# Hybrid depthwise-conv and chunk-gated MLP layer, prompt plus decode

A Trainium2 kernel in Tile, and a series of changes to it. Each change is traced through the code, then its result is given.

The kernel normalises 1,032 token rows, transposes them into three `hx` groups of `GW` = 344 columns, and multiplies them by 48 input weight blocks, each split into `wh` and `wl` float32r parts, accumulating in "bank" tiles of PSUM. `evac` turns each step's three banks into gates, convolution inputs or chunk values. Deferred convolution and layer-norm work sits in the `fill` queue, which `pump` releases between matmuls by comparing estimated tensor-engine and vector-engine times. The output phase runs 48 steps over the 16 `w_out` blocks, for three groups and two halves, adds the residual in `yt`, and applies the final RMS norm. Most SBUF tiles share 16 "u" slots, PSUM tiles share eight "bank" slots, and tracked reads and writes of the tiles order the engines.

## The reference

~~~python
import jax, jax.numpy as jnp
from jax import lax
import numpy as np
D_MODEL = 1024
BATCH = 1
SEQ = 1024
DEPTH = 1
DEC_BATCH = 8
DEC_SEQ = 1
PAST_LEN = 8192
PAGE_SIZE = 128
EXPAND = 2
D_MIX = EXPAND * D_MODEL
W_A = D_MIX // 2
W_B = D_MIX - W_A
CONV_WIDTH = 31
B_HEADS = 8
B_HEAD_DIM = W_B // B_HEADS
CHUNK = 128
D_IN = 3 * W_A + 3 * W_B
EPS = 1e-6
kernel_name = "hybrid_conv_chunkgmlp_decode_step"
def _rmsnorm(x, g):
    xf = x.astype(jnp.float32)
    y = xf * lax.rsqrt(jnp.mean(xf * xf, axis=-1, keepdims=True) + EPS)
    return (y * g.astype(jnp.float32)).astype(x.dtype)
def _layernorm(x, g, b):
    xf = x.astype(jnp.float32)
    mu = jnp.mean(xf, axis=-1, keepdims=True)
    var = jnp.mean(jnp.square(xf - mu), axis=-1, keepdims=True)
    y = (xf - mu) * lax.rsqrt(var + EPS)
    return (y * g.astype(jnp.float32) + b.astype(jnp.float32)).astype(x.dtype)
def _depthwise_conv_valid(x_padded, w, b):
    c = x_padded.shape[-1]
    out = lax.conv_general_dilated(
        x_padded, w[:, None, :].astype(x_padded.dtype), window_strides=(1,), padding="VALID",
        dimension_numbers=("NWC", "WIO", "NWC"), feature_group_count=c)
    return out + b
def _spatial_gate(v, w_s, b_s):
    L = v.shape[2]
    mask = jnp.tril(jnp.ones((L, L), dtype=bool))
    ws = jnp.where(mask[None], w_s[:, :L, :L], jnp.zeros((), w_s.dtype))
    out = jnp.einsum("hts,ncshd->ncthd", ws, v)
    return out + jnp.transpose(b_s[:, :L])[None, None, :, :, None]
def _layer(x, conv_buf, chunk_len, norm_g, w_in, conv_w, conv_b, a_ln_g, a_ln_b,
           b_ln_g, b_ln_b, w_s, b_s, w_out):
    n, t, _ = x.shape
    h = _rmsnorm(x, norm_g)
    z = h @ w_in
    a_val, a_gl, a_gate, b_u, b_v, b_gate = jnp.split(
        z, [W_A, 2 * W_A, 3 * W_A, 3 * W_A + W_B, 3 * W_A + 2 * W_B], axis=-1)
    a_in = a_val * jax.nn.sigmoid(a_gl)
    a_seq = jnp.concatenate([conv_buf, a_in], axis=1)
    a_conv = _depthwise_conv_valid(a_seq, conv_w, conv_b)
    a_out = jax.nn.silu(_layernorm(a_conv, a_ln_g, a_ln_b)) * jax.nn.silu(a_gate)
    new_buf = a_seq[:, -(CONV_WIDTH - 1):]
    vn = _layernorm(b_v, b_ln_g, b_ln_b)
    vc = vn.reshape(n, t // chunk_len, chunk_len, B_HEADS, B_HEAD_DIM)
    gated = _spatial_gate(vc, w_s, b_s).reshape(n, t, W_B)
    b_out = b_u * gated * jax.nn.silu(b_gate)
    y = x + jnp.concatenate([a_out, b_out], axis=-1) @ w_out
    return y, new_buf, b_v[:, -chunk_len:]
def setup_inputs(seed: int = 0) -> dict:
    key = jax.random.key(seed)
    ks = jax.random.split(key, 16)
    f32 = jnp.float32
    x_prompt = jax.random.normal(ks[0], (BATCH, SEQ, D_MODEL), f32)
    x_sample = jax.random.normal(ks[1], (DEC_BATCH, DEC_SEQ, D_MODEL), f32)
    state_conv = 0.5 * jax.random.normal(ks[2], (DEPTH, DEC_BATCH, CONV_WIDTH - 1, W_A), f32)
    norm_g = 1.0 + 0.01 * jax.random.normal(ks[3], (DEPTH, D_MODEL), f32)
    w_in = jax.random.normal(ks[4], (DEPTH, D_MODEL, D_IN), f32) * D_MODEL ** -0.5
    conv_w = jax.random.normal(ks[5], (DEPTH, CONV_WIDTH, W_A), f32) * CONV_WIDTH ** -0.5
    conv_b = 0.01 * jax.random.normal(ks[6], (DEPTH, W_A), f32)
    a_ln_g = 1.0 + 0.01 * jax.random.normal(ks[7], (DEPTH, W_A), f32)
    a_ln_b = 0.01 * jax.random.normal(ks[8], (DEPTH, W_A), f32)
    b_ln_g = 1.0 + 0.01 * jax.random.normal(ks[9], (DEPTH, W_B), f32)
    b_ln_b = 0.01 * jax.random.normal(ks[10], (DEPTH, W_B), f32)
    w_s = jax.random.normal(ks[11], (DEPTH, B_HEADS, CHUNK, CHUNK), f32) * CHUNK ** -0.5
    b_s = 1.0 + 0.01 * jax.random.normal(ks[12], (DEPTH, B_HEADS, CHUNK), f32)
    w_out = jax.random.normal(ks[13], (DEPTH, D_MIX, D_MODEL), f32) * (0.5 * D_MIX ** -0.5)
    final_g = 1.0 + 0.01 * jax.random.normal(ks[14], (D_MODEL,), f32)
    return {"x_prompt": x_prompt, "x_sample": x_sample, "state_conv": state_conv,
            "norm_g": norm_g, "w_in": w_in, "conv_w": conv_w, "conv_b": conv_b,
            "a_ln_g": a_ln_g, "a_ln_b": a_ln_b, "b_ln_g": b_ln_g, "b_ln_b": b_ln_b,
            "w_s": w_s, "b_s": b_s, "w_out": w_out, "final_g": final_g}
def reference(x_prompt, x_sample, state_conv, norm_g, w_in, conv_w, conv_b, a_ln_g, a_ln_b,
              b_ln_g, b_ln_b, w_s, b_s, w_out, final_g):
    hp = x_prompt
    hs = x_sample
    conv_p, conv_s, v_p, v_s = [], [], [], []
    for l in range(DEPTH):
        params = (norm_g[l], w_in[l], conv_w[l], conv_b[l], a_ln_g[l], a_ln_b[l],
                  b_ln_g[l], b_ln_b[l], w_s[l], b_s[l], w_out[l])
        zero_buf = jnp.zeros((hp.shape[0], CONV_WIDTH - 1, W_A), hp.dtype)
        hp, cb_p, vr_p = _layer(hp, zero_buf, CHUNK, *params)
        hs, cb_s, vr_s = _layer(hs, state_conv[l].astype(hs.dtype), hs.shape[1], *params)
        conv_p.append(cb_p)
        conv_s.append(cb_s)
        v_p.append(vr_p)
        v_s.append(vr_s)
    y_prompt = _rmsnorm(hp, final_g)
    y_sample = _rmsnorm(hs, final_g)
    conv_state_prompt = jnp.stack(conv_p, axis=0)
    conv_state_sample = jnp.stack(conv_s, axis=0)
    chunk_v_prompt = jnp.stack(v_p, axis=0)
    chunk_v_sample = jnp.stack(v_s, axis=0)
    return (y_prompt, y_sample, conv_state_prompt, conv_state_sample, chunk_v_prompt, chunk_v_sample)
_first_inputs = setup_inputs
def setup_inputs(seed=0):
    import zlib
    import numpy as np
    out = dict(_first_inputs(seed))
    spreads = {}
    factors = {}
    for name, (base, spread) in spreads.items():
        noise = np.random.default_rng([zlib.crc32(name.encode()), seed]).standard_normal(out[name].shape)
        drawn = base * np.exp(spread * noise) if base else spread * noise
        out[name] = __import__('jax').numpy.asarray(drawn.astype(out[name].dtype))
    for name, factor in factors.items():
        out[name] = (out[name] * factor).astype(out[name].dtype)
    return out
_narrow_inputs = setup_inputs
def setup_inputs(seed=0):
    out = dict(_narrow_inputs(seed))
    wider = {'norm_g': 6.33,
     'conv_b': 12.0,
     'a_ln_g': 12.0,
     'a_ln_b': 12.0,
     'b_ln_g': 12.0,
     'b_ln_b': 12.0,
     'b_s': 12.0,
     'final_g': 6.44}
    for name, times in wider.items():
        mean = out[name].mean()
        out[name] = (mean + times * (out[name] - mean)).astype(out[name].dtype)
    return out
_drawn_inputs = setup_inputs
def setup_inputs(seed=0):
    import zlib
    import numpy as np
    out = dict(_drawn_inputs(seed))
    spreads = {}
    factors = {'a_ln_g': 3.144, 'a_ln_b': 3.979, 'b_ln_g': 3.311, 'b_ln_b': 3.472}
    for name, (base, spread) in spreads.items():
        noise = np.random.default_rng([zlib.crc32(name.encode()), seed]).standard_normal(out[name].shape)
        drawn = base * np.exp(spread * noise) if base else spread * noise
        out[name] = __import__('jax').numpy.asarray(drawn.astype(out[name].dtype))
    for name, factor in factors.items():
        out[name] = (out[name] * factor).astype(out[name].dtype)
    return out
~~~

## The kernel

This version passes the check below.

~~~python
from collections import deque
from contextlib import ExitStack
import concourse.bass as bass
import concourse.tile as tile
from concourse import mybir
from concourse._compat import with_exitstack
from concourse.masks import make_identity
F32 = mybir.dt.float32
F32R = mybir.dt.float32r
AF = mybir.ActivationFunctionType
ALU = mybir.AluOpType
D = 1024
NP_ = 1024
NS = 8
NT = NP_ + NS
KT = 8
NG = 3
GW = NT // NG
WD = (128, 128, GW - 256)
CW = 31
H = CW - 1
EPS = 1e-6
UB = 4256
@with_exitstack
def body(ctx, tc, x_p, x_s, xT, w_in, w_out, state, stateT, conv_w, vecs, norm_g, wsT, w00, b_s,
         yT, cs_p, cs_s, cv_p, cv_s):
    nc = tc.nc
    cpool = ctx.enter_context(tc.tile_pool(name="cpool", bufs=1))
    pool = ctx.enter_context(tc.tile_pool(name="pool", bufs=1))
    psp = ctx.enter_context(tc.tile_pool(name="psp", bufs=8, space=bass.MemoryType.PSUM))
    def U(shape, name, dt=F32):
        return pool.tile(shape, dt, tag="u", name=name, bufs=16)
    def BIG(shape, name, dt=F32):
        return pool.tile(shape, dt, tag="big", name=name, bufs=9)
    def HW(name):
        return pool.tile([128, KT, 2, GW], F32R, tag="hw", name=name, bufs=3)
    def MS(name):
        return psp.tile([128, 512], F32, tag="bank", name=name)
    def ZP(name):
        return [MS(f"{name}_{g}") for g in range(NG)]
    def C(shape, name, dt=F32):
        return cpool.tile(shape, dt, name=name)
    V = nc.vector
    A = nc.scalar
    T = nc.tensor
    G = nc.gpsimd
    ident = C([128, 128], "ident")
    make_identity(nc, ident)
    ones_m = C([128, 128], "ones_m")
    G.memset(ones_m, 1.0 / D)
    nhalf = C([128, 16], "nhalf")
    G.memset(nhalf, -0.5)
    vec = C([128, 7, 8], "vec")
    cw = C([128, 8, CW], "cw")
    w00t = C([8, 8], "w00t")
    dW = C([8, 8, 8], "dW")
    csmp = C([128, 8, 8], "csmp")
    small = C([128, 40], "small")
    st6 = C([128, 8, 4, 6], "st6")
    st6s = C([8, 2, 6], "st6s")
    mv = C([128, 9, 2], "mv")
    rs = C([128, 3, 9], "rs")
    CB, AG, AB, BG, BB, NGC, FG = range(7)
    est = {"pe": 0.0, "dve": 0.0}
    def dve(c):
        est["dve"] = max(est["dve"], est["pe"]) + c
    fill = deque()
    def pump(margin=1.0):
        while fill and est["dve"] < est["pe"] + margin:
            kind, cost, fn = fill[0]
            if kind == "pe" and margin < 1e8 and est["pe"] < est["dve"] + 1.5:
                return
            fill.popleft()
            fn()
            if kind == "pe":
                est["pe"] += cost
            else:
                dve(cost)
    steps = []
    a_k = [("gl", "val")]
    def pair(k):
        steps.extend([("gl", k), ("val", k)])
    def bpair(h):
        steps.extend([("bg", h), ("bu", h)])
    pair(0)
    for q in range(4):
        steps.extend([("v", 2 * q), ("v", 2 * q + 1)])
        pair(q + 1)
    bpair(0); pair(5); bpair(1); pair(6); bpair(2); pair(7)
    for h in range(3, 8):
        bpair(h)
    steps.extend(("ag", k) for k in range(8))
    N_IN = len(steps)
    steps.extend(("o", (g, half, nt)) for g in range(NG) for half in (1, 0) for nt in range(8))
    base = {"val": 0, "gl": 8, "ag": 16, "bu": 24, "v": 32, "bg": 40}
    NST = len(steps)
    wr, wh, wl = {}, {}, {}
    def load_w(s):
        if s < NST:
            kind, k = steps[s]
            wr[s] = U([128, KT * 128], f"wr{s}")
            src = w_out[k[1], k[2]] if kind == "o" else w_in[base[kind] + k]
            nc.sync.dma_start(wr[s], src.rearrange("p k n -> p (k n)"))
    def split_w(s):
        if s < NST:
            r = wr.pop(s)
            wh[s] = U([128, KT * 128], f"wh{s}", F32R)
            A.activation(wh[s], r, AF.Copy)
            wl[s] = U([128, KT * 128], f"wl{s}", F32R)
            V.tensor_tensor(out=wl[s], in0=r, in1=wh[s], op=ALU.subtract)
            dve(1.15)
    hx = [HW(f"hx{g}") for g in range(NG)]
    xt = {}
    def load_x(i):
        g, c = divmod(i, 3)
        n = WD[c]
        r = g * GW + 128 * c
        xt[i] = U([n, D], f"x{i}")
        if i < 8:
            nc.sync.dma_start(xt[i], x_p[r:r + n, :])
        else:
            nc.sync.dma_start(xt[i][:n - NS, :], x_p[r:, :])
            nc.sync.dma_start(xt[i][n - NS:, :], x_s)
    def rstd_x(i):
        n = WD[i % 3]
        junk = U([n, D], f"xj{i}")
        A.activation(junk, xt[i], AF.Square, accum_out=small[:n, i:i + 1])
        V.tensor_scalar(out=small[:n, 10 + i:11 + i], in0=small[:n, i:i + 1], scalar1=1.0 / D,
                        scalar2=EPS, op0=ALU.mult, op1=ALU.add)
        G.tensor_tensor(out=small[:n, 20 + i:21 + i], in0=small[:n, 10 + i:11 + i],
                        in1=nhalf[:n, :1], op=ALU.pow)
        return small[:n, 20 + i:21 + i]
    def norm_x(i):
        n = WD[i % 3]
        r = rstd_x(i)
        V.scalar_tensor_tensor(out=xt[i], in0=xt[i], scalar=r, in1=gbc[:n], op0=ALU.mult, op1=ALU.mult)
    def trans_x(i):
        g, c = divmod(i, 3)
        n = WD[c]
        o = 128 * c
        x = xt.pop(i)
        for q in range(2):
            p = MS(f"xp{i}_{q}")
            pv = p.rearrange("p (k t) -> p k t", k=4)
            for k in range(4):
                kk = 4 * q + k
                T.transpose(pv[:, k, :n], x[:, kk * 128:(kk + 1) * 128], ident[:n, :n])
            est["pe"] += 0.43
            hv = hx[g][:, 4 * q:4 * q + 4, 0, o:o + n]
            A.activation(hv, pv[:, :, :n], AF.Copy)
            V.tensor_tensor(out=hx[g][:, 4 * q:4 * q + 4, 1, o:o + n], in0=pv[:, :, :n], in1=hv,
                            op=ALU.subtract)
    zp = {}
    def mm(s, kts, groups, out=None):
        for kt in kts:
            cs = slice(kt * 128, kt * 128 + 128)
            for (w, e, first, last) in ((wh[s], 0, kt == 0, False), (wh[s], 1, False, False),
                                        (wl[s], 0, False, kt == KT - 1)):
                for g in groups:
                    T.matmul(zp[s][g][:, :GW], lhsT=w[:, cs], rhs=hx[g][:, kt, e, :],
                             start=first, stop=last)
                    est["pe"] += 0.1434
    def done_mm(s):
        wh.pop(s)
        wl.pop(s)
    sig, apad, cc, bg_t, t2, sgt = {}, {}, {}, {}, {}, {}
    vn = {}
    mixb = {}
    vsm = U([NS, D], "vsm")
    cst = U([H + NS, D], "cst")
    Ssum = [None]
    def get_c(k):
        if k // 2 not in cc:
            cc[k // 2] = BIG([128, 2, NT], f"c{k // 2}")
        return cc[k // 2][:, k % 2, :]
    def conv_items(k):
        ap = apad[k]
        st = {}
        def start():
            c = get_c(k)
            st["c"] = c
            st["b"] = U([128, NP_], f"accb{k}")
            A.activation(c[:, :NP_], ap[:, 0:NP_], AF.Identity, scale=cw[:, k, 0:1],
                         bias=vec[:, CB, k:k + 1])
            A.activation(st["b"], ap[:, 1:1 + NP_], AF.Copy, scale=cw[:, k, 1:2])
            V.scalar_tensor_tensor(out=c[:, NP_:], in0=ap[:, H + NP_:H + NT], scalar=cw[:, k, H:CW],
                                   in1=csmp[:, k, :], op0=ALU.mult, op1=ALU.add)
        fill.append(("dve", 0.1, start))
        def tap(j):
            def f():
                o = st["c"][:, :NP_] if j % 2 == 0 else st["b"]
                V.scalar_tensor_tensor(out=o, in0=ap[:, j:j + NP_], scalar=cw[:, k, j:j + 1],
                                       in1=o, op0=ALU.mult, op1=ALU.add)
            return f
        for j in range(2, CW):
            fill.append(("dve", 1.2, tap(j)))
        def fin():
            c = st["c"]
            V.tensor_tensor(out=c[:, :NP_], in0=c[:, :NP_], in1=st["b"], op=ALU.add)
            apad.pop(k)
        fill.append(("dve", 1.15, fin))
        def acc():
            if k == 0:
                return
            if k == 1:
                Ssum[0] = U([128, NT], "ssum")
                V.tensor_tensor(out=Ssum[0], in0=get_c(0), in1=get_c(1), op=ALU.add)
            else:
                V.tensor_tensor(out=Ssum[0], in0=Ssum[0], in1=get_c(k), op=ALU.add)
        fill.append(("dve", 1.15 if k else 0.0, acc))
    ln = {}
    def ln_items():
        def mean():
            ln["m"] = U([128, NT], "lnmean")
            for g in range(NG):
                p = MS(f"lnm{g}")
                T.matmul(p[:, :GW], lhsT=ones_m, rhs=Ssum[0][:, g * GW:(g + 1) * GW], start=True, stop=True)
                A.activation(ln["m"][:, g * GW:(g + 1) * GW], p[:, :GW], AF.Copy)
            ln["q"] = U([128, NT], "lnq")
        fill.append(("pe", 1.8, mean))
        def cen(k):
            def f():
                c = get_c(k)
                V.tensor_tensor(out=c, in0=c, in1=ln["m"], op=ALU.subtract)
                if k == 0:
                    A.activation(ln["q"], c, AF.Square)
                else:
                    ln["s", k] = U([128, NT], f"lns{k}")
                    A.activation(ln["s", k], c, AF.Square)
            return f
        def qacc(k):
            def f():
                V.tensor_tensor(out=ln["q"], in0=ln["q"], in1=ln.pop(("s", k)), op=ALU.add)
            return f
        for k in range(8):
            fill.append(("dve", 1.15, cen(k)))
            if k >= 2:
                fill.append(("dve", 1.15, qacc(k - 1)))
        fill.append(("dve", 1.15, qacc(7)))
        def var():
            p = MS("lnv")
            for c in range(9):
                n = 128 if c < 8 else NS
                T.matmul(p[:n, c:c + 1], lhsT=ln["q"][:, 128 * c:128 * c + n], rhs=ones_m[:, :1],
                         start=True, stop=True)
            V.tensor_scalar(out=rs[:, 0, :8], in0=p[:, :8], scalar1=EPS, scalar2=None, op0=ALU.add)
            V.tensor_scalar(out=rs[:NS, 0, 8:9], in0=p[:NS, 8:9], scalar1=EPS, scalar2=None, op0=ALU.add)
            G.tensor_tensor(out=rs[:, 1, :8], in0=rs[:, 0, :8], in1=nhalf[:, :8], op=ALU.pow)
            G.tensor_tensor(out=rs[:NS, 1, 8:9], in0=rs[:NS, 0, 8:9], in1=nhalf[:NS, :1], op=ALU.pow)
            est["dve"] = max(est["dve"], est["pe"]) + 4.0
        fill.append(("pe", 2.0, var))
        def bc():
            ln["r"] = U([128, NT], "lnr")
            for q in range(3):
                p = MS(f"lnb{q}")
                w = 512 if q < 2 else NS
                for c in range(4 * q, min(4 * q + 4, 9)):
                    n = 128 if c < 8 else NS
                    o = 128 * (c - 4 * q)
                    T.matmul(p[:, o:o + n], lhsT=rs[:n, 1, c:c + 1].to_broadcast([n, 128]),
                             rhs=ident[:n, :n], start=True, stop=True)
                A.activation(ln["r"][:, 512 * q:512 * q + w], p[:, :w], AF.Copy)
            est["dve"] = max(est["dve"], est["pe"]) + 2.5
        fill.append(("pe", 2.0, bc))
        def nrm(k):
            def f():
                c = get_c(k)
                V.tensor_tensor(out=c, in0=c, in1=ln["r"], op=ALU.mult)
                A.activation(c, c, AF.Silu, scale=vec[:, AG, k:k + 1], bias=vec[:, AB, k:k + 1])
                ln["a", k] = True
            return f
        for k in range(8):
            fill.append(("dve", 1.15, nrm(k)))
    def v_transposes(k, vt):
        j, e = divmod(k, 2)
        if e == 0:
            vn[j] = BIG([128, 8, 256], f"vn{j}")
        def part(q):
            def f():
                p = MS(f"vp{k}_{q}")
                if q < 2:
                    pv = p.rearrange("p (c d) -> p c d", c=4)
                    for c in range(4):
                        t0 = 128 * (4 * q + c)
                        T.transpose(pv[:, c, :], vt[:, t0:t0 + 128], ident)
                    A.activation(vn[j][:, 4 * q:4 * q + 4, 128 * e:128 * e + 128], pv, AF.Copy)
                else:
                    T.transpose(p[:NS, :128], vt[:, NP_:], ident)
                    A.activation(vsm[:, 128 * k:128 * k + 128], p[:NS, :128], AF.Copy)
                est["pe"] += 0.44
            return f
        return [part(0), part(1), part(2)]
    def v_stats(j):
        nc.sync.dma_start(cv_p[:, 256 * j:256 * j + 256], vn[j][:, 7, :])
        for c in range(8):
            V.bn_stats(st6[:, c, j, :], vn[j][:, c, :])
        dve(8 * 0.35)
    def v_aggr():
        nc.sync.dma_start(cv_s, vsm)
        for c in range(8):
            V.bn_aggr(mv[:, c, :], st6[:, c, :, :])
        for q in range(2):
            V.bn_stats(st6s[:, q, :], vsm[:, 512 * q:512 * q + 512])
        V.bn_aggr(mv[:NS, 8, :], st6s)
        dve(4.0)
        for (n, a, b) in ((128, 0, 8), (NS, 8, 9)):
            V.tensor_scalar(out=rs[:n, 0, a:b], in0=mv[:n, a:b, 1], scalar1=EPS, scalar2=None, op0=ALU.add)
            G.tensor_tensor(out=rs[:n, 1, a:b], in0=rs[:n, 0, a:b], in1=nhalf[:n, :b - a], op=ALU.pow)
        for (n, a, b) in ((128, 0, 8), (NS, 8, 9)):
            V.scalar_tensor_tensor(out=rs[:n, 2, a:b], in0=mv[:n, a:b, 0], scalar=-1.0, in1=rs[:n, 1, a:b],
                                   op0=ALU.mult, op1=ALU.mult)
    def v_norm(j, queue):
        def one(c):
            return lambda: A.activation(vn[j][:, c, :], vn[j][:, c, :], AF.Identity, scale=rs[:, 1, c:c + 1],
                                        bias=rs[:, 2, c:c + 1])
        queue.extend(one(c) for c in range(8))
        if j == 0:
            queue.append(lambda: A.activation(vsm, vsm, AF.Identity, scale=rs[:NS, 1, 8:9], bias=rs[:NS, 2, 8:9]))
    def gate_head(h):
        j, e = divmod(h, 2)
        t = U([128, NT], f"t2_{h}")
        t2[h] = t
        def part(q):
            def f():
                p = MS(f"gp{h}_{q}")
                if q < 2:
                    pv = p.rearrange("p (c d) -> p c d", c=4)
                    for c in range(4):
                        T.matmul(pv[:, c, :], lhsT=vn[j][:, 4 * q + c, 128 * e:128 * e + 128],
                                 rhs=wst[:, h, :], start=True, stop=True)
                    V.scalar_tensor_tensor(
                        out=t[:, 512 * q:512 * q + 512].rearrange("p (c d) -> p c d", c=4), in0=pv,
                        scalar=vec[:, BG, h:h + 1], in1=cg[:, h:h + 1, :].to_broadcast([128, 4, 128]),
                        op0=ALU.mult, op1=ALU.add)
                    dve(0.65)
                    est["pe"] += 0.87
                else:
                    T.matmul(p[:, :NS], lhsT=vsm[:, 128 * h:128 * h + 128], rhs=dW[:, h, :],
                             start=True, stop=True)
                    V.scalar_tensor_tensor(
                        out=t[:, NP_:], in0=p[:, :NS], scalar=vec[:, BG, h:h + 1],
                        in1=cg[:, h, 0:1].to_broadcast([128, NS]), op0=ALU.mult, op1=ALU.add)
                    dve(0.15)
                    est["pe"] += 0.22
            return f
        return [part(0), part(1), part(2)]
    def evac(s):
        kind, k = steps[s]
        z = [b[:, :GW] for b in zp.pop(s)]
        def act(t, func):
            for g in range(NG):
                A.activation(t[:, g * GW:(g + 1) * GW], z[g], func)
        def mul(out, t):
            for g in range(NG):
                V.tensor_tensor(out=out[:, g * GW:(g + 1) * GW], in0=z[g], in1=t[:, g * GW:(g + 1) * GW], op=ALU.mult)
            dve(1.3)
        if kind == "gl":
            sig[k] = U([128, NT], f"sig{k}")
            act(sig[k], AF.Sigmoid)
            return []
        if kind == "val":
            ap = U([128, H + NT], f"apad{k}")
            apad[k] = ap
            V.memset(ap[:, :H], 0.0)
            mul(ap[:, H:], sig.pop(k))
            conv_items(k)
            if k == 7:
                ln_items()
            def tr():
                p = MS(f"cp{k}")
                T.transpose(p[:H + NS, :128], ap[:, NP_:NP_ + H + NS], ident)
                A.activation(cst[:, 128 * k:128 * k + 128], p[:H + NS, :128], AF.Copy)
                est["pe"] += 0.11
                if k == 7:
                    nc.sync.dma_start(cs_p, cst[:H, :])
                    nc.sync.dma_start(cs_s[:, H - 1, :], cst[H:, :])
            return [tr]
        if kind == "v":
            vt = U([128, NT], f"vt{k}")
            act(vt, AF.Copy)
            out = v_transposes(k, vt)
            if k % 2:
                out.append(lambda: v_stats(k // 2))
            if k == 7:
                out.append(v_aggr)
            return out
        if kind == "bg":
            bg_t[k] = U([128, NT], f"sgb{k}")
            act(bg_t[k], AF.Silu)
            return gate_head(k)
        if kind == "bu":
            g = bg_t.pop(k)
            mul(g, g)
            if k % 2 == 0:
                mixb[k // 2] = BIG([128, 2, NT], f"mb{k // 2}")
            V.tensor_tensor(out=mixb[k // 2][:, k % 2, :], in0=g, in1=t2.pop(k), op=ALU.mult)
            dve(1.15)
            return []
        if kind == "ag":
            sgt[k] = U([128, NT], f"sga{k}")
            act(sgt[k], AF.Silu)
            def fin():
                c = get_c(k)
                V.tensor_tensor(out=c, in0=c, in1=sgt.pop(k), op=ALU.mult)
            fill.append(("dve", 1.15, fin))
            return []
    m_ = {}
    yt = {}
    osq = {}
    po = {}
    def mixsrc(half, kt):
        return (mixb if half else cc)[kt // 2][:, kt % 2, :]
    def prep_m(g, half, kt):
        if kt == 0:
            m_[g, half] = HW(f"m{g}_{half}")
        m = m_[g, half]
        src = mixsrc(half, kt)[:, g * GW:(g + 1) * GW]
        A.activation(m[:, kt, 0, :], src, AF.Copy)
        V.tensor_tensor(out=m[:, kt, 1, :], in0=src, in1=m[:, kt, 0, :], op=ALU.subtract)
        dve(0.45)
    def mmo(s, kts):
        _, (g, half, nt) = steps[s]
        m = m_[g, half]
        z = po[g, nt]
        for kt in kts:
            cs = slice(kt * 128, kt * 128 + 128)
            for (w, e) in ((wh[s], 0), (wh[s], 1), (wl[s], 0)):
                T.matmul(z, lhsT=w[:, cs], rhs=m[:, kt, e, :], start=(half == 1 and kt == 0 and e == 0 and w is wh[s]),
                         stop=(half == 0 and kt == KT - 1 and w is wl[s]))
                est["pe"] += 0.1434
    def load_xr(g):
        for q in range(3):
            n = 3 if q < 2 else 2
            yt[g, q] = U([128, 3, GW], f"yt{g}_{q}")
            nc.sync.dma_start(yt[g, q][:, :n, :],
                              xT[384 * q:384 * q + 128 * n, g * GW:(g + 1) * GW].rearrange("(t p) s -> p t s", p=128))
    def evac_o(g, nt):
        y = yt[g, nt // 3][:, nt % 3, :]
        V.tensor_tensor(out=y, in0=po.pop((g, nt)), in1=y, op=ALU.add)
        t = U([128, GW], f"os{g}_{nt}")
        A.activation(t, y, AF.Square)
        if nt == 0:
            osq[g] = t
        elif nt < 7:
            V.tensor_tensor(out=osq[g], in0=osq[g], in1=t, op=ALU.add)
        else:
            osq[g, 7] = t
        dve(0.9)
    CH = ((0, 128), (128, 128), (256, GW - 256))
    def stat_o(g):
        p = MS(f"ov{g}")
        for c, (o, n) in enumerate(CH):
            T.matmul(p[:n, c:c + 1], lhsT=osq[g][:, o:o + n], rhs=ones_m[:, :1], start=True, stop=False)
            T.matmul(p[:n, c:c + 1], lhsT=osq[g, 7][:, o:o + n], rhs=ones_m[:, :1], start=False, stop=True)
        V.tensor_scalar(out=rs[:, 0, 0:2], in0=p[:, 0:2], scalar1=EPS, scalar2=None, op0=ALU.add)
        V.tensor_scalar(out=rs[:CH[2][1], 0, 2:3], in0=p[:CH[2][1], 2:3], scalar1=EPS, scalar2=None, op0=ALU.add)
        G.tensor_tensor(out=rs[:, 1, 0:3], in0=rs[:, 0, 0:3], in1=nhalf[:, :3], op=ALU.pow)
    def norm_o(g):
        p = MS(f"ob{g}")
        for c, (o, n) in enumerate(CH):
            T.matmul(p[:, o:o + n], lhsT=rs[:n, 1, c:c + 1].to_broadcast([n, 128]), rhs=ident[:n, :n],
                     start=True, stop=True)
        for nt in range(8):
            y = yt[g, nt // 3][:, nt % 3, :]
            V.scalar_tensor_tensor(out=y, in0=y, scalar=vec[:, FG, nt:nt + 1], in1=p[:, :GW], op0=ALU.mult,
                                   op1=ALU.mult)
            def put(nt=nt, y=y):
                nc.sync.dma_start(yT[128 * nt:128 * nt + 128, g * GW:(g + 1) * GW], y)
            if g < 2:
                outq.append(put)
            else:
                put()
        dve(4.0)
    outq = deque()
    with tc.manual_schedule():
        load_x(0)
        grow = U([1, D], "grow")
        nc.sync.dma_start(grow, norm_g)
        load_x(1)
        load_x(2)
        load_w(0)
        nc.sync.dma_start(vec, vecs)
        load_x(3)
        load_w(1)
        load_x(4)
        load_x(5)
        load_x(6)
        nc.sync.dma_start(cw, conv_w)
        gbc = U([128, D], "gbc")
        dg = U([128, 3, 128], "dg")
        pg = [MS(f"gb{q}") for q in range(2)]
        for q in range(2):
            T.matmul(pg[q], lhsT=ones_m[:1, :], rhs=grow[:, 512 * q:512 * q + 512], start=True, stop=True)
        for i in range(3):
            r = rstd_x(i)
            n = WD[i]
            V.tensor_scalar(out=dg[:n, i, :n], in0=ident[:n, :n], scalar1=r, scalar2=None, op0=ALU.mult)
            if i < 2:
                A.activation(gbc[:, 512 * i:512 * i + 512], pg[i], AF.Copy, scale=float(D))
        split_w(0)
        def t0(kt):
            p = MS(f"xd{kt}")
            for i in range(3):
                n = WD[i]
                T.matmul(p[:, 128 * i:128 * i + n], lhsT=xt[i][:, 128 * kt:128 * kt + 128], rhs=dg[:n, i, :n],
                         start=True, stop=True)
            est["pe"] += 0.65
            A.activation(hx[0][:, kt, 0, :], p[:, :GW], AF.Copy, scale=vec[:, NGC, kt:kt + 1])
            V.scalar_tensor_tensor(out=hx[0][:, kt, 1, :], in0=p[:, :GW], scalar=vec[:, NGC, kt:kt + 1],
                                   in1=hx[0][:, kt, 0, :], op0=ALU.mult, op1=ALU.subtract)
        for kt in range(3):
            t0(kt)
        norm_x(3)
        zp[0] = ZP("zp0")
        for kt in range(3, 8):
            t0(kt)
            mm(0, [kt - 3], [0])
            if kt == 4:
                split_w(1)
            if kt == 6:
                norm_x(4)
        mm(0, [5, 6, 7], [0])
        norm_x(5)
        trans_x(3)
        load_x(7)
        zp[1] = [MS("zp1_0")]
        mm(1, range(0, 4), [0])
        trans_x(4)
        load_x(8)
        mm(1, range(4, 8), [0])
        trans_x(5)
        load_w(2)
        norm_x(6)
        zp[1] += [MS("zp1_1"), MS("zp1_2")]
        mm(0, range(0, 4), [1])
        trans_x(6)
        norm_x(7)
        mm(0, range(4, 8), [1])
        trans_x(7)
        norm_x(8)
        mm(1, range(0, 4), [1])
        trans_x(8)
        split_w(2)
        load_w(3)
        mm(1, range(4, 8), [1])
        mm(0, range(0, 8), [2])
        evac(0)
        done_mm(0)
        wst = U([128, 8, 128], "wst")
        nc.sync.dma_start(wst, wsT)
        nc.sync.dma_start(w00t, w00.to_broadcast([8, 8]))
        bsb = U([128, 8, 128], "bsb")
        nc.sync.dma_start(bsb, b_s.to_broadcast([128, 8, 128]))
        stt = BIG([128, 8, 8, H], "stt")
        nc.sync.dma_start(stt, stateT)
        mm(1, range(0, 8), [2])
        G.affine_select(out=wst, in_=wst, pattern=[[0, 8], [1, 128]], compare_op=ALU.is_ge, fill=0.0,
                        base=0, channel_multiplier=-1)
        V.tensor_tensor(out=stt, in0=stt, in1=cw[:, :, None, :H].to_broadcast([128, 8, 8, H]), op=ALU.mult)
        V.tensor_reduce(out=csmp, in_=stt, axis=mybir.AxisListType.X, op=ALU.add)
        V.tensor_tensor(out=csmp, in0=csmp, in1=vec[:, CB, :, None].to_broadcast([128, 8, 8]), op=ALU.add)
        V.tensor_tensor(out=dW, in0=ident[:8, None, :8].to_broadcast([8, 8, 8]),
                        in1=w00t[:, :, None].to_broadcast([8, 8, 8]), op=ALU.mult)
        dve(5.0)
        nc.sync.dma_start(cs_s[:, :H - 1, :], state[:, 1:, :])
        cg = U([128, 8, 128], "cg")
        def make_c():
            for q in range(2):
                p = MS(f"rsum{q}")
                T.matmul(p, lhsT=ones_m, rhs=wst[:, 4 * q:4 * q + 4, :], start=True, stop=True)
                est["pe"] += 0.86
                for e in range(4):
                    h = 4 * q + e
                    V.tensor_scalar(out=cg[:, h, :], in0=p[:, 128 * e:128 * e + 128],
                                    scalar1=vec[:, BB, h:h + 1], scalar2=float(D), op0=ALU.mult, op1=ALU.mult)
            V.tensor_tensor(out=cg, in0=cg, in1=bsb, op=ALU.add)
            dve(3.0)
        afill = deque()
        for s in range(2, N_IN):
            zp[s] = ZP(f"zp{s}")
            last = s == N_IN - 1
            if not last:
                mm(s, [0], range(NG))
            else:
                mm(s, range(0, 4), [0])
            work = list(evac(s - 1))
            done_mm(s - 1)
            if s == 2:
                work.append(make_c)
            load_w(s + 2)
            split_w(s + 1)
            if last:
                load_w(s + 3)
            pump()
            if last:
                mm(s, range(4, 8), [0])
                for kt in range(8):
                    prep_m(0, 1, kt)
                for g in (1, 2):
                    mm(s, range(0, 4), [g])
                    pump()
                    mm(s, range(4, 8), [g])
                    pump()
                continue
            mm(s, [1], range(NG))
            pump()
            mm(s, [2], range(NG))
            pump()
            for i, kt in enumerate(range(3, 8)):
                if i < len(work):
                    work[i]()
                for _ in range(2):
                    if afill:
                        afill.popleft()()
                pump()
                mm(s, [kt], range(NG))
                pump()
            if steps[s] == ("gl", 4):
                for j in range(4):
                    v_norm(j, afill)
        evac(N_IN - 1)
        done_mm(N_IN - 1)
        for kt in range(8):
            fill.append(("dve", 0.0, lambda kt=kt: prep_m(0, 0, kt)))
        pend = None
        for s in range(N_IN, NST):
            _, (g, half, nt) = steps[s]
            if half == 1:
                po[g, nt] = MS(f"po{g}_{nt}")[:, :GW]
            mmo(s, range(0, 2))
            if s > N_IN:
                done_mm(s - 1)
            if pend:
                evac_o(*pend)
                pend = None
            load_w(s + 3)
            split_w(s + 1)
            if half == 1 and nt == 1:
                load_xr(g)
            elif outq:
                outq.popleft()()
            if half == 0 and nt == 0:
                m_.pop((g, 1))
            mmo(s, range(2, 5))
            pump(8.0)
            if half == 1:
                if g > 0 and nt == 1:
                    stat_o(g - 1)
                if g > 0 and nt == 3:
                    norm_o(g - 1)
                if g > 0:
                    prep_m(g, 0, nt)
                elif nt == 7:
                    pump(1e9)
            elif g < 2:
                prep_m(g + 1, 1, nt)
            mmo(s, range(5, 8))
            pump(8.0)
            if half == 0:
                pend = (g, nt)
        evac_o(*pend)
        stat_o(2)
        norm_o(2)
_INS = ["x_p", "x_s", "xT", "w_in", "w_out", "state", "stateT", "conv_w", "vecs", "norm_g", "wsT", "w00", "b_s"]
_OUTS = [("yT", (1024, 1032)), ("cs_p", (30, 1024)), ("cs_s", (8, 30, 1024)), ("cv_p", (128, 1024)),
         ("cv_s", (8, 1024))]
def kernel(x_prompt, x_sample, state_conv, norm_g, w_in, conv_w, conv_b, a_ln_g, a_ln_b, b_ln_g, b_ln_b,
           w_s, b_s, w_out, final_g):
    import numpy as np
    import concourse.bacc as bacc
    from concourse.bass_utils import run_bass_kernel_spmd
    def col(v):
        return np.asarray(v).reshape(8, 128).T
    xp = np.asarray(x_prompt)[0]
    xs = np.asarray(x_sample)[:, 0, :]
    st = np.asarray(state_conv)[0]
    ws = np.asarray(w_s)[0]
    arr = {
        "x_p": xp,
        "x_s": xs,
        "xT": np.concatenate([xp, xs], axis=0).T,
        "w_in": np.asarray(w_in)[0].reshape(8, 128, 48, 128).transpose(2, 1, 0, 3),
        "w_out": np.asarray(w_out)[0].reshape(2, 8, 128, 8, 128).transpose(0, 3, 2, 1, 4),
        "state": st,
        "stateT": st.transpose(2, 0, 1).reshape(8, 128, 8, 30).transpose(1, 0, 2, 3),
        "conv_w": np.asarray(conv_w)[0].T.reshape(8, 128, 31).transpose(1, 0, 2),
        "vecs": np.stack([col(v) for v in (conv_b, a_ln_g, a_ln_b, b_ln_g, b_ln_b, norm_g, final_g)], axis=1),
        "norm_g": np.asarray(norm_g).reshape(1, 1024),
        "wsT": ws.transpose(2, 0, 1),
        "w00": ws[:, 0, 0].reshape(1, 8),
        "b_s": np.asarray(b_s).reshape(1, 8, 128),
    }
    arr = {k: np.ascontiguousarray(v) for k, v in arr.items()}
    nc = bacc.Bacc("TRN2", target_bir_lowering=False, num_devices=1)
    args = [nc.dram_tensor(n, arr[n].shape, mybir.dt.from_np(arr[n].dtype), kind="ExternalInput").ap() for n in _INS]
    args += [nc.dram_tensor(n, s, F32, kind="ExternalOutput").ap() for n, s in _OUTS]
    with tile.TileContext(nc) as tc:
        body(tc, *args)
    r = run_bass_kernel_spmd(nc, [arr], core_ids=[0]).results[0]
    y = np.ascontiguousarray(r["yT"].T)
    return (y[:1024].reshape(1, 1024, 1024), y[1024:].reshape(8, 1, 1024),
            r["cs_p"].reshape(1, 1, 30, 1024), r["cs_s"].reshape(1, 8, 30, 1024),
            r["cv_p"].reshape(1, 1, 128, 1024), r["cv_s"].reshape(1, 8, 1, 1024))
~~~

## The check

Each version is built for the chip and then run in the instruction-level simulator with its race detector on. The run must end, and the outputs must be finite and agree with the reference within bounds. A version can fail by a data race (a PSUM bank conflict among them), a semaphore race, a deadlock, NaN or inf, wrong values, a read of memory that it has not written, or a refusal by the build. The simulator fills memory that was never written with NaN and refuses most reads of bytes that still belong to an earlier tile. Tile gives a tile its slot at its first write; tiles of one tag take their slots in the order in which the code first writes them, while other ready work may be reordered; a deadlock over slots is found when the kernel is built.

## Change 1, to the kernel above

~~~diff
--- before.py
+++ after.py
@@ -20,6 +20,8 @@
 CW = 31
 H = CW - 1
 EPS = 1e-6
+WARM = 14
+LAG = 2
 UB = 4256
 @with_exitstack
 def body(ctx, tc, x_p, x_s, xT, w_in, w_out, state, stateT, conv_w, vecs, norm_g, wsT, w00, b_s,
@@ -123,7 +125,7 @@
             nc.sync.dma_start(xt[i][n - NS:, :], x_s)
     def rstd_x(i):
         n = WD[i % 3]
-        junk = U([n, D], f"xj{i}")
+        junk = U([n, D], f"xj{i}") if i < 3 else xjunk[:n]
         A.activation(junk, xt[i], AF.Square, accum_out=small[:n, i:i + 1])
         V.tensor_scalar(out=small[:n, 10 + i:11 + i], in0=small[:n, i:i + 1], scalar1=1.0 / D,
                         scalar2=EPS, op0=ALU.mult, op1=ALU.add)
@@ -132,7 +134,7 @@
         return small[:n, 20 + i:21 + i]
     def norm_x(i):
         n = WD[i % 3]
-        r = rstd_x(i)
+        r = small[:n, 20 + i:21 + i]
         V.scalar_tensor_tensor(out=xt[i], in0=xt[i], scalar=r, in1=gbc[:n], op0=ALU.mult, op1=ALU.mult)
     def trans_x(i):
         g, c = divmod(i, 3)
@@ -486,17 +488,24 @@
         load_x(5)
         load_x(6)
         nc.sync.dma_start(cw, conv_w)
+        warm = MS("warm")
+        for _ in range(WARM):
+            T.matmul(warm[:, :128], lhsT=ones_m, rhs=ident, start=True, stop=True)
         gbc = U([128, D], "gbc")
+        xjunk = U([128, D], "xjunk")
         dg = U([128, 3, 128], "dg")
         pg = [MS(f"gb{q}") for q in range(2)]
         for q in range(2):
             T.matmul(pg[q], lhsT=ones_m[:1, :], rhs=grow[:, 512 * q:512 * q + 512], start=True, stop=True)
+        def gcopy(q):
+            V.tensor_scalar(out=gbc[:, 512 * q:512 * q + 512], in0=pg[q], scalar1=float(D), scalar2=None,
+                            op0=ALU.mult)
         for i in range(3):
             r = rstd_x(i)
             n = WD[i]
             V.tensor_scalar(out=dg[:n, i, :n], in0=ident[:n, :n], scalar1=r, scalar2=None, op0=ALU.mult)
             if i < 2:
-                A.activation(gbc[:, 512 * i:512 * i + 512], pg[i], AF.Copy, scale=float(D))
+                gcopy(i)
         split_w(0)
         def t0(kt):
             p = MS(f"xd{kt}")
@@ -508,41 +517,41 @@
             A.activation(hx[0][:, kt, 0, :], p[:, :GW], AF.Copy, scale=vec[:, NGC, kt:kt + 1])
             V.scalar_tensor_tensor(out=hx[0][:, kt, 1, :], in0=p[:, :GW], scalar=vec[:, NGC, kt:kt + 1],
                                    in1=hx[0][:, kt, 0, :], op0=ALU.mult, op1=ALU.subtract)
-        for kt in range(3):
+        zp[0] = ZP("zp0")
+        extra = {0: [lambda: rstd_x(3)], 1: [lambda: norm_x(3)], 2: [lambda: split_w(1)], 3: [lambda: rstd_x(4)],
+                 4: [lambda: norm_x(4)], 5: [lambda: rstd_x(5)], 6: [lambda: norm_x(5)], 7: [lambda: load_x(7)]}
+        for kt in range(8):
             t0(kt)
-        norm_x(3)
-        zp[0] = ZP("zp0")
-        for kt in range(3, 8):
-            t0(kt)
-            mm(0, [kt - 3], [0])
-            if kt == 4:
-                split_w(1)
-            if kt == 6:
-                norm_x(4)
-        mm(0, [5, 6, 7], [0])
-        norm_x(5)
+            if kt >= LAG:
+                mm(0, [kt - LAG], [0])
+            for f in extra[kt]:
+                f()
+        mm(0, range(8 - LAG, 8), [0])
+        load_x(8)
+        zp[1] = ZP("zp1")
+        mm(1, range(0, 3), [0])
         trans_x(3)
-        load_x(7)
-        zp[1] = [MS("zp1_0")]
-        mm(1, range(0, 4), [0])
+        mm(1, range(3, 6), [0])
         trans_x(4)
-        load_x(8)
-        mm(1, range(4, 8), [0])
+        rstd_x(6)
+        mm(1, range(6, 8), [0])
         trans_x(5)
         load_w(2)
         norm_x(6)
-        zp[1] += [MS("zp1_1"), MS("zp1_2")]
-        mm(0, range(0, 4), [1])
+        rstd_x(7)
+        mm(0, range(0, 5), [1])
+        norm_x(7)
+        rstd_x(8)
         trans_x(6)
-        norm_x(7)
-        mm(0, range(4, 8), [1])
+        mm(0, range(5, 8), [1])
+        mm(1, range(0, 2), [1])
+        norm_x(8)
         trans_x(7)
-        norm_x(8)
-        mm(1, range(0, 4), [1])
+        mm(1, range(2, 6), [1])
         trans_x(8)
+        load_w(3)
+        mm(1, range(6, 8), [1])
         split_w(2)
-        load_w(3)
-        mm(1, range(4, 8), [1])
         mm(0, range(0, 8), [2])
         evac(0)
         done_mm(0)
@@ -591,6 +600,7 @@
             split_w(s + 1)
             if last:
                 load_w(s + 3)
+                split_w(s + 2)
             pump()
             if last:
                 mm(s, range(4, 8), [0])
@@ -634,11 +644,12 @@
                 evac_o(*pend)
                 pend = None
             load_w(s + 3)
-            split_w(s + 1)
-            if half == 1 and nt == 1:
+            split_w(s + 2)
+            if half == 0 and nt == 0:
                 load_xr(g)
-            elif outq:
-                outq.popleft()()
+            for _ in range(2):
+                if outq:
+                    outq.popleft()()
             if half == 0 and nt == 0:
                 m_.pop((g, 1))
             mmo(s, range(2, 5))
~~~

The change adds warm-up matmuls, shares one `xjunk`, separates `rstd_x` from `norm_x`, reorders the opening, runs output-phase `split_w` two steps ahead, and moves `load_xr` and the `outq` drain. Two things are to be checked: whether the sixteen "u" slots cover every tile live when `split_w(s + 2)` writes `wh` and `wl`, and whether each `norm_x(i)` follows its `rstd_x(i)` and both `gcopy` calls.

The fullest point of the opening is `split_w(1)` at `kt` 2. Seven `x` tiles, `gbc`, `dg`, `xjunk`, `wh0`, `wl0` and `wr1` are held, and `wh1` and `wl1` bring the count to 15; `grow` ended with the `pg` matmuls. An output step touches `wr` of `s + 2` and `s + 3` and the `wh`/`wl` pairs of `s`, `s + 1`, `s + 2`: eight tiles. `load_xr(g)` adds three `yt` only after two puts per step at `nt` 4 to 7 have issued the previous group's eight, and the squares add two, giving 13 of `bufs=16`. Step 47 also needs the `fill` tiles gone: by the `est` costs the layer norm ends about step 44, so one `sga` tile stands beside those eight. `wr[s + 2]` always exists: the last input step loads 49 and 50 and splits 48 and 49.

Both `gcopy` calls stand in the three-tile loop, before any `t0`. In `extra`, `rstd_x` of 3, 4, 5 has keys 0, 3, 5 and `norm_x` has 1, 4, 6. Below, `rstd_x` precedes `norm_x` for 6, 7 and 8, and each `trans_x(i)` comes later still. Every column `small[:n, 20 + i:21 + i]` is written before it is read, and `xjunk` has no reader.

Verdict: it passes the check.

Result: the version passed the check.

## Change 2, on top of change 1

~~~diff
--- before.py
+++ after.py
@@ -20,7 +20,7 @@
 CW = 31
 H = CW - 1
 EPS = 1e-6
-WARM = 14
+WARM = 11
 LAG = 2
 UB = 4256
 @with_exitstack
@@ -504,8 +504,6 @@
             r = rstd_x(i)
             n = WD[i]
             V.tensor_scalar(out=dg[:n, i, :n], in0=ident[:n, :n], scalar1=r, scalar2=None, op0=ALU.mult)
-            if i < 2:
-                gcopy(i)
         split_w(0)
         def t0(kt):
             p = MS(f"xd{kt}")
@@ -518,8 +516,8 @@
             V.scalar_tensor_tensor(out=hx[0][:, kt, 1, :], in0=p[:, :GW], scalar=vec[:, NGC, kt:kt + 1],
                                    in1=hx[0][:, kt, 0, :], op0=ALU.mult, op1=ALU.subtract)
         zp[0] = ZP("zp0")
-        extra = {0: [lambda: rstd_x(3)], 1: [lambda: norm_x(3)], 2: [lambda: split_w(1)], 3: [lambda: rstd_x(4)],
-                 4: [lambda: norm_x(4)], 5: [lambda: rstd_x(5)], 6: [lambda: norm_x(5)], 7: [lambda: load_x(7)]}
+        extra = {0: [lambda: rstd_x(3), lambda: gcopy(0)], 1: [lambda: gcopy(1), lambda: norm_x(3)],
+                 2: [lambda: split_w(1)], 3: [lambda: rstd_x(4)], 4: [lambda: norm_x(4)], 5: [lambda: rstd_x(5)], 6: [lambda: norm_x(5)], 7: [lambda: load_x(7)]}
         for kt in range(8):
             t0(kt)
             if kt >= LAG:
~~~

The change lowers `WARM` to 11 and moves the two `gcopy` calls from the three-tile `rstd_x` loop into `extra`, around the first `t0` steps. Two things are to be checked: whether both halves of `gbc` are written before `norm_x(3)` reads them, and whether the eight "bank" slots suffice while `pg` stays live beside the `xd` tiles and `zp[0]`.

`extra[0]` runs `rstd_x(3)` and then `gcopy(0)`, which writes columns 0 to 511 of `gbc`. `extra[1]` runs `gcopy(1)`, which writes columns 512 to 1023, and only then `norm_x(3)`. Nothing else reads `gbc` before that: `t0` takes its gain from `vec[:, NGC, kt:kt + 1]`. The later `norm_x` calls in `extra` stand at keys 4 and 6, after their `rstd_x` at keys 3 and 5. The whole of `gbc` is therefore written before its first reader.

A bank is taken at the first write, so `ZP("zp0")` itself takes none; `zp0_0` takes one at `mm(0, [0], [0])` in step `kt` 2, because `LAG` is 2. Until `gcopy(1)` the banks in use are `warm`, `gb0`, `gb1`, `xd0` and `xd1`, five at most. Adding `xd2` and `zp0_0` gives seven of eight even if nothing had been released. By then both `gb` tiles have had their only reader, and each `xd` tile ends with its two reads inside `t0`. The remaining 11 warm-up matmuls only overwrite `warm`, which no line reads, so the longer life of `pg` fits.

Verdict: it passes the check.

Result: the version passed the check.

## Change 3, on top of change 1

~~~diff
--- before.py
+++ after.py
@@ -504,8 +504,6 @@
             r = rstd_x(i)
             n = WD[i]
             V.tensor_scalar(out=dg[:n, i, :n], in0=ident[:n, :n], scalar1=r, scalar2=None, op0=ALU.mult)
-            if i < 2:
-                gcopy(i)
         split_w(0)
         def t0(kt):
             p = MS(f"xd{kt}")
@@ -518,8 +516,9 @@
             V.scalar_tensor_tensor(out=hx[0][:, kt, 1, :], in0=p[:, :GW], scalar=vec[:, NGC, kt:kt + 1],
                                    in1=hx[0][:, kt, 0, :], op0=ALU.mult, op1=ALU.subtract)
         zp[0] = ZP("zp0")
-        extra = {0: [lambda: rstd_x(3)], 1: [lambda: norm_x(3)], 2: [lambda: split_w(1)], 3: [lambda: rstd_x(4)],
-                 4: [lambda: norm_x(4)], 5: [lambda: rstd_x(5)], 6: [lambda: norm_x(5)], 7: [lambda: load_x(7)]}
+        extra = {0: [lambda: gcopy(0)], 1: [lambda: gcopy(1), lambda: rstd_x(3)], 2: [lambda: norm_x(3)],
+                 3: [lambda: rstd_x(4)], 4: [lambda: split_w(1)], 5: [lambda: norm_x(4), lambda: rstd_x(5)],
+                 6: [lambda: load_x(7)], 7: [lambda: norm_x(5)]}
         for kt in range(8):
             t0(kt)
             if kt >= LAG:
@@ -600,7 +599,6 @@
             split_w(s + 1)
             if last:
                 load_w(s + 3)
-                split_w(s + 2)
             pump()
             if last:
                 mm(s, range(4, 8), [0])
@@ -644,12 +642,11 @@
                 evac_o(*pend)
                 pend = None
             load_w(s + 3)
-            split_w(s + 2)
-            if half == 0 and nt == 0:
+            split_w(s + 1)
+            if half == 1 and nt == 1:
                 load_xr(g)
-            for _ in range(2):
-                if outq:
-                    outq.popleft()()
+            elif outq:
+                outq.popleft()()
             if half == 0 and nt == 0:
                 m_.pop((g, 1))
             mmo(s, range(2, 5))
~~~

The change moves `gcopy` into a rearranged `extra` table and returns the output phase to splitting one step ahead, with the earlier `load_xr` and `outq` placement. Two things are to be checked: whether each output step's `wh` and `wl` are written from a loaded `wr` before `mmo` reads them, and whether the "u" slots can supply `load_x(7)` at its earlier place in the loop.

`N_IN` is 48 and `NST` is 96. Input step 46 loads `wr[48]`; step 47 runs `load_w(49)`, `split_w(48)` and `load_w(50)`. Output step `s` runs `split_w(s + 1)`: step 48 pops 49, step 49 pops 50, and from step 50 on the popped tile was loaded two steps earlier, by the `load_w` of step `s - 2`. `mmo(s + 1, ...)` begins in the following step, and `split_w(96)` does nothing. Every pair is thus written from a loaded tile before use. An output step holds at most three `wr`, two `wh`/`wl` pairs, six `yt` and two square tiles, 15 of 16 slots.

`load_x(7)` is now at key 6. Held there are `x0` to `x6`, `gbc`, `xjunk`, `dg`, and `wh0`, `wl0`, `wh1`, `wl1`, which is 14; `wr1` ended in `split_w(1)` at key 4. The tile `x7` makes 15, so it need not wait for `x0` to `x2`. The norms hold too: `gcopy` is at keys 0 and 1, `rstd_x` at 1, 3, 5, and `norm_x` at 2, 5, 7.

Verdict: it passes the check.

Result: the version passed the check.

## Change 4, on top of change 3

~~~diff
--- before.py
+++ after.py
@@ -20,8 +20,9 @@
 CW = 31
 H = CW - 1
 EPS = 1e-6
-WARM = 14
+WARM = 11
 LAG = 2
+PEWAIT = 2.5
 UB = 4256
 @with_exitstack
 def body(ctx, tc, x_p, x_s, xT, w_in, w_out, state, stateT, conv_w, vecs, norm_g, wsT, w00, b_s,
@@ -498,8 +499,7 @@
         for q in range(2):
             T.matmul(pg[q], lhsT=ones_m[:1, :], rhs=grow[:, 512 * q:512 * q + 512], start=True, stop=True)
         def gcopy(q):
-            V.tensor_scalar(out=gbc[:, 512 * q:512 * q + 512], in0=pg[q], scalar1=float(D), scalar2=None,
-                            op0=ALU.mult)
+            A.activation(gbc[:, 512 * q:512 * q + 512], pg[q], AF.Copy, scale=float(D))
         for i in range(3):
             r = rstd_x(i)
             n = WD[i]
@@ -525,16 +525,15 @@
                 mm(0, [kt - LAG], [0])
             for f in extra[kt]:
                 f()
+        load_x(8)
+        trans_x(3)
         mm(0, range(8 - LAG, 8), [0])
-        load_x(8)
         zp[1] = ZP("zp1")
-        mm(1, range(0, 3), [0])
-        trans_x(3)
-        mm(1, range(3, 6), [0])
         trans_x(4)
+        mm(1, range(0, 4), [0])
         rstd_x(6)
-        mm(1, range(6, 8), [0])
         trans_x(5)
+        mm(1, range(4, 8), [0])
         load_w(2)
         norm_x(6)
         rstd_x(7)
~~~

The change lowers `WARM`, adds an unused `PEWAIT`, moves `gcopy` to the scalar engine, and issues `load_x(8)` and `trans_x(3)` to `trans_x(5)` earlier among the matmuls. Two things are to be checked: whether each moved `trans_x` still follows the `norm_x` that finishes its `xt`, and whether the "bank" slots hold the transpose tiles beside the open `zp[0]` and `zp[1]` accumulations.

The `extra` table runs `norm_x(3)` at key 2, `norm_x(4)` at key 5 and `norm_x(5)` at key 7, all inside the `for kt in range(8)` loop. The three moved `trans_x` calls stand after that loop, so each reads a finished `xt`. `gcopy` at keys 0 and 1 writes `gbc` on the scalar engine; the vector engine first reads it at key 2, through a tracked dependency. `trans_x(3)` fills `hx[1]`, while the remaining `mm(0, ...)` on group 0 reads `hx[0]`, so those two do not touch each other's data.

Each `MS` tile is 512 fp32 values, one 2 KiB bank. After the loop `zp0_0` is open, and the `xd` tiles end with `t0`'s two reads. `trans_x(3)` and `trans_x(4)` take four banks, `zp1_0` takes one at `mm(1, range(0, 4), [0])`, and `trans_x(5)` takes two: eight in all, even with no `xp` tile released. The Trainium skill's PSUM page says a starting matmul clears written-bits only in its own bank, so the interleaved transposes leave the open sums intact.

Verdict: it passes the check.

Result: the version passed the check.

## Change 5, on top of change 3

~~~diff
--- before.py
+++ after.py
@@ -504,6 +504,8 @@
             r = rstd_x(i)
             n = WD[i]
             V.tensor_scalar(out=dg[:n, i, :n], in0=ident[:n, :n], scalar1=r, scalar2=None, op0=ALU.mult)
+            if i < 2:
+                gcopy(i)
         split_w(0)
         def t0(kt):
             p = MS(f"xd{kt}")
@@ -516,9 +518,8 @@
             V.scalar_tensor_tensor(out=hx[0][:, kt, 1, :], in0=p[:, :GW], scalar=vec[:, NGC, kt:kt + 1],
                                    in1=hx[0][:, kt, 0, :], op0=ALU.mult, op1=ALU.subtract)
         zp[0] = ZP("zp0")
-        extra = {0: [lambda: gcopy(0)], 1: [lambda: gcopy(1), lambda: rstd_x(3)], 2: [lambda: norm_x(3)],
-                 3: [lambda: rstd_x(4)], 4: [lambda: split_w(1)], 5: [lambda: norm_x(4), lambda: rstd_x(5)],
-                 6: [lambda: load_x(7)], 7: [lambda: norm_x(5)]}
+        extra = {0: [lambda: rstd_x(3)], 1: [lambda: norm_x(3)], 2: [lambda: split_w(1)], 3: [lambda: rstd_x(4)],
+                 4: [lambda: norm_x(4)], 5: [lambda: rstd_x(5)], 6: [lambda: norm_x(5)], 7: [lambda: load_x(7)]}
         for kt in range(8):
             t0(kt)
             if kt >= LAG:
~~~

The change puts the two `gcopy` calls back into the three-tile `rstd_x` loop and restores the former `extra` table, leaving the output phase alone. Two things are to be checked: whether every `norm_x(i)` in `extra` follows its `rstd_x(i)` and the writes of `gbc`, and whether the "u" slots suffice for `wh` and `wl` when `split_w(1)` comes at step 2.

The three-tile loop calls `gcopy(0)` at `i` 0 and `gcopy(1)` at `i` 1, so all 1,024 columns of `gbc` are written before the first `t0`. In `extra`, `rstd_x(3)` is at key 0 and `norm_x(3)` at 1, `rstd_x(4)` at 3 and `norm_x(4)` at 4, `rstd_x(5)` at 5 and `norm_x(5)` at 6. Each pair therefore writes its `small` column one step before reading it. `trans_x(3)` to `trans_x(5)` come after the loop and find normalised rows.

At key 2 `split_w(1)` reads `wr1`, loaded before the loop, and writes `wh1` and `wl1`. Held there are `x0` to `x6` (7), `gbc`, `dg` and `xjunk` (3), `wh0` and `wl0` (2), `wr1` (1) and the two new tiles: 15 of 16 slots. `grow` ended at the two `pg` matmuls, `wr0` at `split_w(0)`, and the `xj` tiles have no reader. Once `wr1` is free the count is 14, so `x7` at key 7 is at most the fifteenth. No write waits on a later line.

Verdict: it passes the check.

Result: the version passed the check.
